# A change to a kernel

A Trainium2 kernel in raw Bass. Each change is traced through the code before it is run; then its result is given, and at the end why.

## The inputs

From the reference program:

~~~python
D_MODEL = 1024
BATCH = 1
SEQ = 512
DEPTH = 1
N_META = 16
SB_BLOCK = 128
PAD = SB_BLOCK - N_META
SB_HEADS = 8
SB_HEAD_DIM = 64
SB_WIDTH = SB_HEADS * SB_HEAD_DIM
DN_HEADS = 8
DN_HEAD_DIM = 64
DN_WIDTH = DN_HEADS * DN_HEAD_DIM
DN_CONV = 4
DN_CHUNK = 64
PEER_HEADS = 8
PEER_N_KEYS = 128
PEER_N_EXPERTS = PEER_N_KEYS * PEER_N_KEYS
PEER_QUERY_DIM = 256
PEER_HALF = PEER_QUERY_DIM // 2
PEER_TOPK = 16
PEER_TOKEN_BLOCK = 256
EPS = 1e-6
IN_SPLITS = [SB_WIDTH, SB_WIDTH, SB_WIDTH, 3 * DN_WIDTH, DN_WIDTH, DN_HEADS, DN_HEADS, D_MODEL, D_MODEL]
IN_COLS = sum(IN_SPLITS)
kernel_name = "hybrid_stickbreak_gdn_peer_block"
_drawn_inputs = setup_inputs
def setup_inputs(seed: int = 0) -> dict:
    key = jax.random.key(seed)
    ks = jax.random.split(key, 20)
    f32 = jnp.float32
    def nrm(k, shape, s):
        return jax.random.normal(k, shape, f32) * s
    dt = jnp.exp(jax.random.uniform(ks[8], (DEPTH, DN_HEADS), f32, np.log(1e-3), np.log(1e-1)))
    return {
        "x": nrm(ks[0], (BATCH, SEQ, D_MODEL), 1.0),
        "meta_tokens": nrm(ks[1], (N_META, D_MODEL), 1.0),
        "norm1_g": 1.0 + nrm(ks[2], (DEPTH, D_MODEL), 0.02),
        "w_in": nrm(ks[3], (DEPTH, D_MODEL, IN_COLS), D_MODEL ** -0.5),
        "sb_q_norm_g": 1.0 + nrm(ks[4], (DEPTH, SB_HEAD_DIM), 0.02),
        "sb_k_norm_g": 1.0 + nrm(ks[5], (DEPTH, SB_HEAD_DIM), 0.02),
        "dn_conv_w": nrm(ks[6], (DEPTH, DN_CONV, 3 * DN_WIDTH), DN_CONV ** -0.5),
        "dn_a_log": jnp.log(jax.random.uniform(ks[7], (DEPTH, DN_HEADS), f32, 1.0, 16.0)),
        "dn_dt_bias": dt + jnp.log(-jnp.expm1(-dt)),
        "dn_out_norm_g": 1.0 + nrm(ks[9], (DEPTH, DN_HEAD_DIM), 0.02),
        "w_sb_out": nrm(ks[10], (DEPTH, SB_WIDTH, D_MODEL), SB_WIDTH ** -0.5),
        "w_dn_out": nrm(ks[11], (DEPTH, DN_WIDTH, D_MODEL), DN_WIDTH ** -0.5),
        "w_o": nrm(ks[12], (DEPTH, D_MODEL, D_MODEL), D_MODEL ** -0.5),
        "norm2_g": 1.0 + nrm(ks[13], (DEPTH, D_MODEL), 0.02),
        "peer_w_q": nrm(ks[14], (DEPTH, D_MODEL, PEER_HEADS * PEER_QUERY_DIM), D_MODEL ** -0.5),
        "peer_sub_keys": nrm(ks[15], (DEPTH, 2, PEER_N_KEYS, PEER_HALF), PEER_HALF ** -0.5),
        "peer_u": nrm(ks[16], (DEPTH, PEER_N_EXPERTS, D_MODEL), D_MODEL ** -0.5),
        "peer_v": nrm(ks[17], (DEPTH, PEER_N_EXPERTS, D_MODEL), 0.5),
    }
def setup_inputs(seed=0):
    import zlib
    import numpy as np
    out = dict(_drawn_inputs(seed))
    spreads = {}
    factors = {'sb_q_norm_g': 4.344, 'sb_k_norm_g': 4.16, 'dn_out_norm_g': 2.833}
    for name, (base, spread) in spreads.items():
        noise = np.random.default_rng([zlib.crc32(name.encode()), seed]).standard_normal(out[name].shape)
        drawn = base * np.exp(spread * noise) if base else spread * noise
        out[name] = __import__('jax').numpy.asarray(drawn.astype(out[name].dtype))
    for name, factor in factors.items():
        out[name] = (out[name] * factor).astype(out[name].dtype)
    return out
~~~

## The kernel

This version passes the check below. Parts that the changes do not touch are left out, as marked.

~~~python
import itertools
import math
from contextlib import ExitStack
import concourse.bass as bass
from concourse import mybir
ALU = mybir.AluOpType
ACT = mybir.ActivationFunctionType
F32 = mybir.dt.float32
F32R = mybir.dt.float32r
F16 = mybir.dt.float16
U32 = mybir.dt.uint32
AX_X = mybir.AxisListType.X
P = 128
D = 1024
DC = D // P
META = 16
SEQ = 512
TOK = META + SEQ
NT = SEQ // P
HEADS = 8
HD = 64
# ... lines 22 to 24 left out
TOPK = 16
HK = HEADS * TOPK
LEVELS = 7
# ... lines 28 to 31 left out
def both(ap, count):
    p, w = ap.shape
    return ap.rearrange("p (a w) -> p a w", a=1).broadcast_to([p, count, w])
# ... lines 35 to 40 left out
    def wait(self):
        self.eng.wait_ge(self.sem, self.base + self.count)
# ... lines 43 to 45 left out
def products(nc, out, stationary, moving, first, last):
    (sh, sl), (mh, ml) = stationary, moving
    nc.tensor.matmul(out, sh, mh, start=first, stop=False)
    nc.tensor.matmul(out, sh, ml, start=False, stop=False)
    return nc.tensor.matmul(out, sl, mh, start=False, stop=last)
def constants(nc, ctx, c):
    sb = c["sb"]
    for name in ("ones", "negones", "ident", "tri", "neglow", "blocks", "strict"):
# ... lines 54 to 60 left out
MID = TOK // 2
# ... lines 62 to 81 left out
def last_in_banks(j):
    return max([b for b in range(j) if set(chunk_banks(b)) & set(chunk_banks(j))], default=None)
ATT = [(e, kb) for e in range(2) for kb in range(NT, -1, -1)]
# ... lines 85 to 90 stand in the diff
    UNITS += [("z", _a + 2)] if _a + 2 < len(ATT) else []
    UNITS += [("soft", _a + 1)] if _a + 1 < len(ATT) else []
UNITS += [("level", 6), ("pv", 0), ("pv", 1), ("products", 6)]
A_OFF = {4: 0, 3: 128, 2: 384, 1: 768, 0: 1280}
# ... lines 95 to 97 left out
class Plan:
    def __init__(self):
        room = [("start", 8), ("sums", 4), ("grow1", 3), ("sums2", 4), ("grow2", 3), ("grow3", 3), ("grow4", 3),
                ("turned", 6)]
        room += [(("kk", n), 2) for n in range(NT + 1)] + [("inverse0", 4)]
        for u, (unit, a) in enumerate(UNITS):
            room += [(("level", a), 2)] if unit == "level" else []
            room += [(("unit", u), 1 if unit == "cum" and UNITS[u + 1][0] == "z" else 0)]
# ... lines 106 to 111 left out
        for at, (i, name, count) in enumerate(order):
# ... lines 113 to 133 left out
def front(nc, c, ap, gates_dram, mixed_dram):
    with ExitStack() as own:
        sb = lambda name, shape, dt=F32: c["sb"](own, name, shape, dt)
        sem = lambda name: own.enter_context(nc.semaphore(name))
        def in_place(name, low_name, shape):
            with ExitStack() as raw:
                whole = c["sb"](raw, name, shape)
            return whole, sb(low_name, shape, F32R)
        c["levels"], c["iota_int"] = sb("levels", [P, LEVELS, P]), sb("iota_int", [P, P], mybir.dt.int32)
# ... lines 143 to 180 left out
        qd = sb("q_decayed", [P, NT + 1, P])
        egr = sb("exp_g_row", [P, NT + 1, P])
        kbg, ktl, vb = (sb(name, [P, NT + 1, P]) for name in ("kbg", "k_tail", "v_beta"))
# ... lines 184 to 192 stand in the diff
        vns = dead[:, 2 * SEQ:2 * SEQ + (NT + 1) * P].rearrange("p (n t) -> p n t", t=P)
        bank = own.enter_context(nc.psum_tensor("psB", [P, 8, 512], F32))
        names = """consts_ready levels_set iota_set gain_scaled x_hi x_lo squared square_used sums_ready sums_done
# ... lines 196 to 200 left out
            first_level qd_ready level_ready xt_ready x_transposed x_ready y_ready y_copied x_products x_updated wt_ready
# ... lines 202 to 204 left out
        S = {name: sem(name) for name in names}
# ... lines 206 to 214 left out
        gq, gk, gdn = small[:, 16:17], small[:, 17:18], small[:, 18:19]
        a_log, dt_bias = small[:, 0:8], small[:, 8:16]
        g, beta, G, neg_beta_exp, tail, last_g = (scalars[:, k, :, :] for k in range(6))
# ... lines 218 to 224 stand in the diff
                   z_masked=8, later_ready=8, cumulated=10, att_exp=10, att_masked=8, att_out=1, att_stored=1,
                   o_normed=1, o_final=1, state_blank=1, att_inputs=1, state_decayed=1)
        inc = lambda ins, name, by=1: ins.then_inc(S[name], by)
        def waiter(eng, i):
            def wait(name, k):
                eng.wait_ge(S[name], i * PER[name] + k)
# ... lines 231 to 235 left out
        def y_bank(t):
            return 2 if t % 2 else 4
        def v_bank(n):
            return 5 if n % 2 else 2
        def half_cols(ap, a, odd):
# ... lines 241 to 246 stand in the diff
            return scalars[0:rows, kind, n, 2 * i:2 * i + 2]
        def split_at(eng, part, i, name):
            for j in PLAN.split.get((i, name), ()):
                part(j)
# ... lines 251 to 293 left out
        def _(pool):
            turn = Turn(pool, pool_steps)
            for name, value in (("eps", EPS), ("ones", 1.0), ("negones", -1.0), ("ident", 0.0), ("tri", 1.0),
                                ("neglow", -1.0), ("blocks", 0.0), ("strict", 1.0)):
                turn(pool.memset(c[name][:, :], value))
            turn(pool.iota(c["iota_int"][:, :], [[1, P]], base=0, channel_multiplier=0))
            turn.wait()
            turn.then(pool.memset(c["blocks"][0:HD, 0:HD], 1.0))
            turn.then(pool.memset(c["blocks"][HD:P, HD:P], 1.0))
# ... lines 303 to 305 left out
            turn(select(c["ident"][:, :], ALU.not_equal, 1.0, 0, [[-1, P]], 1))
            turn(select(c["tri"][:, :], ALU.is_ge, 0.0, 0, [[1, P]], -1))
            turn(select(c["strict"][:, :], ALU.is_gt, 0.0, 0, [[1, P]], -1))
            turn(select(c["neglow"][:, :], ALU.is_ge, 0.0, 0, [[-1, P]], 1))
            turn.wait()
            inc(nc.gpsimd.nop(), "consts_ready")
# ... lines 312 to 316 left out
            turn.then(pool.memset(c["levels"][:, :, :], 0.0))
            for l in range(LEVELS):
                h = 1 << l
                nb = P // (2 * h)
# ... lines 321 to 327 stand in the diff
                        for n in range(n0, n1):
                            last = nc.gpsimd.tensor_tensor(
                                rows_in[0:rows, n, slot:slot + 2, 0:cols], both(c[mask][0:rows, 0:cols], 2),
                                pair_scalar(kind, i, rows, n).rearrange("p (e a) -> p e a", a=1).broadcast_to(
                                    [rows, 2, cols]), ALU.mult)
# ... lines 333 to 335 left out
            for i in range(PAIRS):
                wait = waiter(pool, i)
                for n in range(NT + 1):
                    r = tile_rows(n)
                    wait("decay_beta", n + 1)
                    part = decays[0:r, n, :, 1, 0:r]
                    inc(nc.gpsimd.affine_select(out=part, in_=part, compare_op=ALU.is_ge, fill=0.0, base=0,
                                                pattern=[[0, 2], [1, r]], channel_multiplier=-1), "decay_masked")
                def level(l):
                    for n in range(NT + 1):
# ... lines 346 to 359 stand in the diff
                        q0 = first_query(kb)
                        d = DIAG.index((e, kb))
                        wait("z_soft", a + 1)
# ... lines 363 to 373 left out
                    if unit == "cum":
# ... lines 375 to 378 left out
                        part = a_[:, e, A_OFF[kb]:A_OFF[kb] + P]
                        inc(nc.gpsimd.affine_select(out=part, in_=part, compare_op=ALU.is_gt, fill=0.0, base=0,
# ... lines 381 to 384 left out
        def _(act):
            turn = Turn(act, act_steps)
            def hi(j):
# ... lines 388 to 391 left out
                inc(nc.scalar.activation(ring_h[:, r, :, :], ring[:, r, :, :], ACT.Copy), "w_hi")
            nc.scalar.preload_act_table_set("natural_log_exp_and_others")
            for k in range(DC):
# ... lines 395 to 397 left out
                inc(nc.scalar.activation(xh[:, k, :], x[:, k, :], ACT.Copy, scale=c["gains"][:, k:k + 1]), "x_hi")
# ... lines 399 to 432 left out
            for i in range(PAIRS):
# ... lines 434 to 453 left out
                inc(nc.scalar.activation(sq[:, 0, META:], qz[:, 0, :], ACT.Square), "squares")
# ... lines 455 to 475 left out
                for n in range(NT + 1):
                    r = tile_rows(n)
                    wait("decay_arg", n + 1)
                    if n > 0:
                        for e in range(2):
                            h = slice(e * HD, (e + 1) * HD)
                            last = nc.scalar.activation(egr[h, n, :], bank[h, grow_bank(n), e * P:(e + 1) * P], ACT.Exp)
                        inc(last, "row_exp")
                    part = decays[0:r, n, :, 1, 0:r]
                    inc(nc.scalar.activation(part, part, ACT.Exp), "decay_exp")
                    if n >= 2:
                        split(f"grow{n}")
                split("turned")
                for n in range(NT + 1):
                    split("kk", n)
# ... lines 491 to 498 stand in the diff
                        for n in range(NT + 1):
                            if (a, n) not in STEP_TILES:
# ... lines 501 to 508 stand in the diff
                        r, q0 = tile_rows(kb), first_query(kb)
                        part = az[0:r, a % 2, q0:]
                        if a == 0:
# ... lines 512 to 515 left out
                        turn.then(nc.scalar.activation(part, bank[0:r, a % 2, q0:], ACT.Abs))
                        turn.then(nc.scalar.activation(part, part, ACT.Exp, scale=-1.0))
                        inc(nc.scalar.activation(part, part, ACT.Ln, bias=c["ones"][0:r, 0:1]), "z_ln")
                    elif unit == "cum":
# ... lines 520 to 524 left out
                    split("unit", u)
                wait("wt_ready", 1)
                inc(nc.scalar.activation(wt[:, 1:, :], bank[:, 4, :].rearrange("p (n c) -> p n c", c=P), ACT.Copy),
                    "wt_copied")
                split("wt")
                for n in range(NT + 1):
                    r = tile_rows(n)
                    wait("v_new_ready", n + 1)
                    inc(nc.scalar.activation(vns[0:r, n, :], bank[0:r, v_bank(n), 0:P], ACT.Copy), "v_new_copied")
# ... lines 534 to 538 left out
                inc(nc.scalar.activation(rt[:, 0, 0:SEQ], bank[:, 3, :], ACT.Ln, bias=c["eps"][:, :],
                                         scale=1.0 / HD), "o_log")
# ... lines 541 to 544 left out
        def _(dve):
            turn = Turn(dve, dve_steps)
# ... lines 547 to 551 left out
            def take(j):
# ... lines 553 to 555 left out
                if kind in PROJ_ROWS:
# ... lines 557 to 559 left out
                    halves = lambda row: row.rearrange("p (s t) -> p s t", s=2)
# ... lines 561 to 574 left out
            def convolve(i, ws):
                done = {}
                for j in range(3, -1, -1):
                    for w in ws:
                        raw, s = proj[:, w + 1, :], 3 - j
                        tap = c["conv_w"][:, w, i, j:j + 1]
                        if s == 0:
                            dve.wait_ge(S["w_taken"], CHUNKS.index((("dq", "dk", "dv")[w], i)) + 1)
# ... lines 583 to 650 left out
            for i in range(PAIRS):
# ... lines 652 to 691 left out
                dve.wait_ge(S["w_taken"], CHUNKS.index(("q", i)) + 1)
# ... lines 693 to 699 left out
                nc.vector.scalar_tensor_tensor(out=kq[:, 1:, 1, :], in0=tiles(act_[:, 0, META:]), scalar=HD ** -0.5,
                                               in1=tiles(rt[:, 2, META:]), op0=ALU.mult, op1=ALU.mult)
                nc.vector.tensor_tensor(kq[:, 1:, 0, :], tiles(act_[:, 1, META:]), tiles(rt[:, 3, META:]), ALU.mult)
                inc(nc.vector.tensor_tensor(kq[:, 0, 0, 0:META], act_[:, 1, 0:META], rt[:, 3, 0:META], ALU.mult),
# ... lines 704 to 714 left out
                for out, src, kind in ((kbg, 4, 3), (ktl, 4, 4), (vb, 2, 1)):
                    nc.vector.tensor_tensor(
                        out[:, 1:, :].rearrange("p n (e d) -> p n e d", e=2),
                        bank[:, src, :].rearrange("p (n e d) -> p n e d", e=2, d=HD),
                        scalars[:, kind, 1:, 2 * i:2 * i + 2].rearrange("p n (e a) -> p n e a", a=1).broadcast_to(
                            [P, NT, 2, HD]), ALU.mult)
                for out, src, kind in ((ktl, 0, 4), (vb, P, 1)):
                    last = nc.vector.tensor_tensor(
                        out[0:META, 0, :].rearrange("p (e d) -> p e d", e=2),
                        bank[0:META, 5, src:src + P].rearrange("p (e d) -> p e d", e=2),
                        pair_scalar(kind, i, META, 0).rearrange("p (e a) -> p e a", a=1).broadcast_to([META, 2, HD]),
                        ALU.mult)
                inc(last, "kv_ready")
                at("turned")
                for n in range(NT + 1):
# ... lines 730 to 732 left out
                    inc(nc.vector.tensor_tensor(
                        mtat[0:r, n, :, 0:w, 0:r],
                        bank[0:r, kk_bank(n):kk_bank(n) + 2, 0:w * r].rearrange("p e (w c) -> p e w c", w=w),
                        decays[0:r, n, :, 0:w, 0:r], ALU.mult), "kk_used")
                    at("kk", n)
# ... lines 738 to 750 stand in the diff
                        for n in range(NT + 1):
# ... lines 752 to 764 stand in the diff
                    elif unit == "soft":
                        e, kb = ATT[a]
                        r, q0 = tile_rows(kb), first_query(kb)
# ... lines 768 to 773 left out
                    elif unit == "pv" and a == 1:
# ... lines 775 to 778 left out
                    at("unit", u)
                wait("x_updated", len(STEP_TILES))
                for e in range(2):
                    last = nc.vector.memset(bank[e * HD:(e + 1) * HD, 3, (1 - e) * HD:(2 - e) * HD], 0.0)
# ... lines 783 to 810 left out
        def _(pe):
            mm = nc.tensor.matmul
# ... lines 813 to 828 left out
            def v_step(t, n, k):
                lo_col = 0 if n == 0 else tile_cols(n)[0]
                tokens = tuple(part[:, k, lo_col:lo_col + P] for part in (xh, xl))
                for s in range(2):
                    cols = slice(s * MID, (s + 1) * MID)
# ... lines 834 to 871 left out
            for i in range(PAIRS):
                wait = waiter(pe, i)
                half = lambda e: slice(e * HD, (e + 1) * HD)
# ... lines 875 to 885 left out
                def grow(n):
# ... lines 887 to 889 left out
                    inc(mm(bank[:, grow_bank(n), 0:4 * r].rearrange("p (k c) -> p k c", k=4), c["ones"][0:r, :],
# ... lines 891 to 909 left out
                for n in range(1, NT + 1):
                    lo, hi = tile_cols(n)
                    nc.tensor.transpose(bank[:, 4, (n - 1) * P:n * P], kq[:, n, 0, :], c["ident"][:, :])
                    nc.tensor.transpose(bank[:, 2, (n - 1) * P:n * P], act_[:, 2, lo:hi], c["ident"][:, :])
                nc.tensor.transpose(bank[0:META, 5, 0:P], kq[:, 0, 0, 0:META], c["ident"][:, :])
                inc(nc.tensor.transpose(bank[0:META, 5, P:2 * P], act_[:, 2, 0:META], c["ident"][:, :]), "transposed")
                fill("turned")
                wait("kv_ready", 1)
                for n in range(NT + 1):
# ... lines 919 to 921 left out
                    for e in range(2):
                        last = mm(bank[0:r, kk_bank(n) + e, 0:w * r].rearrange("p (w c) -> p w c", w=w),
                                  kq[half(e), n, 0, 0:r], kq[half(e), n, 0:w, 0:r], start=True, stop=True)
                    inc(last, "kk")
                    fill("kk", n)
                for n in range(NT + 1):
                    r = tile_rows(n)
                    if n >= 2:
# ... lines 930 to 936 stand in the diff
                for u, (unit, a) in enumerate(UNITS):
                    tiles = [n for n in range(NT + 1) if (a, n) in STEP_TILES]
# ... lines 939 to 954 stand in the diff
                    elif unit == "products":
                        for n in tiles:
                            t, r = STEP_TILES.index((a, n)), tile_rows(n)
# ... lines 958 to 972 stand in the diff
                        r, q0 = tile_rows(kb), first_query(kb)
                        lo, hi = tile_cols(kb)
                        if a == 0:
# ... lines 976 to 978 left out
                        inc(mm(bank[0:r, a % 2, q0:], kn[half(e), lo:hi], qn[half(e), q0:], start=True, stop=False,
                               skip_group_check=True), "z_scores")
                    elif unit == "cum":
                        e, kb = ATT[a]
                        r, q0 = tile_rows(kb), first_query(kb)
                        if kb:
                            wait("z_masked", DIAG.index((e, kb)) + 1)
                        else:
                            wait("z_soft", a + 1)
                        last = mm(bank[0:r, a % 2, q0:], c["neglow"][0:r, 0:r], sp_[0:r, a % 2, q0:], start=False,
                                  stop=kb == NT, skip_group_check=True)
                        if kb < NT:
                            later = q0 + P if kb else 0
                            wait("later_ready", DIAG.index(ATT[a - 1]) + 1)
                            last = mm(bank[0:r, a % 2, later:], c["negones"][:, 0:r], acc[:, (a - 1) % 2, later:],
                                      start=False, stop=True, skip_group_check=True)
                        inc(last, "cumulated")
                    elif unit == "pv":
# ... lines 997 to 999 left out
                        for kb in range(NT + 1):
                            r, q0 = tile_rows(kb), first_query(kb)
                            last = mm(bank[half(e), 0, q0:], v[0:r, kb, i * P + e * HD:i * P + (e + 1) * HD],
                                      a_[0:r, e, A_OFF[kb]:A_OFF[kb] + SEQ - q0], start=kb == 0, stop=kb == NT)
                        if e == 1:
                            inc(last, "att_out")
                    fill("unit", u)
# ... lines 1007 to 1013 stand in the diff
                def corrected_values(n):
                    r = tile_rows(n)
# ... lines 1016 to 1022 stand in the diff
                corrected_values(0)
                for n in range(NT + 1):
                    r = tile_rows(n)
                    if n:
# ... lines 1027 to 1030 left out
                        inc(mm(bank[:, v_bank(n), 0:P], wt[:, n, :], state[:, n, :], start=False, stop=True,
                               skip_group_check=True), "v_new_ready")
                        mm(bank[:, 1, (n - 1) * P:n * P], state[:, n, :], qd[:, n, :], start=True, stop=False,
# ... lines 1034 to 1038 left out
                    if n < NT:
                        if n == 0:
                            wait("state_blank", 1)
                        for e in range(2):
                            last = mm(bank[half(e), 3, half(e)], ktl[0:r, n, half(e)], vns[0:r, n, half(e)], start=True,
                                      stop=True)
                        inc(last, "state_product")
                    if n:
                        for e in range(2):
                            last = mm(bank[half(e), 1, (n - 1) * P:n * P], vns[:, n, half(e)], mtat[:, n, e, 1, :],
# ... lines 1049 to 1053 left out
                inc(mm(bank[:, 3, :], c["blocks"][:, :], sq[:, 0, 0:SEQ], start=True, stop=True), "o_sum")
# ... lines 1055 to 1059 left out
MANY = SEQ - FEW
# ... lines 1061 to 1066 left out
BLOCK = 64
# ... lines 1068 to 1070 left out
STORED = (BLOCKS - KEPT) * BLOCK
GATE_CHUNKS = 4
STORES = [len(range(b, BLOCKS - KEPT, 2)) for b in range(2)]
HALF_ROWS = KEYS * BLOCK
# ... lines 1075 to 1078 left out
def back(nc, c, ap, mix_gates, mixed, acts_dram, gates_dram, out):
    R = 4
    N = KEYS
    u_rows, v_dram = ap["peer_u_rows"], ap["peer_v"]
    with ExitStack() as own:
        sb = lambda name, shape, dt=F32: c["sb"](own, name, shape, dt)
# ... lines 1085 to 1105 left out
        mh, ml = (sb(name, [P, 2, SEQ], F32R)[:, :, 0:MANY] for name in ("w_hi", "w_lo"))
# ... lines 1107 to 1116 left out
        cols = sb("hot_cols", [P, 4, SEQ], F16)
# ... lines 1118 to 1137 left out
        whole = shared[:, at:at + P]
        rows = [shared[:, b * HALF_ROWS:(b + 1) * HALF_ROWS].rearrange("p (j t) -> p j t", t=BLOCK) for b in range(2)]
# ... lines 1140 to 1166 left out
        S = {n: sem("e_" + n) for n in names}
        block = own.enter_context(nc.Block())
        @block.sync
        def _(sp):
# ... lines 1171 to 1188 left out
            def store_rows(b):
                sp.wait_ge(S["gates_moved"], 2 * PER_BLOCK * (b + 1))
                sp.dma_start(gates_dram[:, b, :, :], rows[b % 2]).then_inc(rows_stored[b % 2], 16)
            def load_gates(p):
                j, slot = chunk_at(p), p // GATE_CHUNKS % 2
                sp.dma_start(gates_in[:, slot, :, :, :], gates_dram[:, :, j:j + GATE_CHUNKS, :]).then_inc(
# ... lines 1195 to 1231 left out
        def _(act):
            def hi(s):
# ... lines 1234 to 1236 left out
                nc.scalar.activation(wh[:, s % R, :], raw[:, s % R, :], ACT.Copy).then_inc(S["hi_done"], 1)
            def mixed_row(k):
                act.wait_ge(mixed_loaded[k], 16)
                nc.scalar.activation(oh[:, k, :], mixer_out[:, k, :], ACT.Copy).then_inc(S["mixed_hi"], 1)
            def mix_row(m):
                act.wait_ge(S["mix_ready"], m + 1)
                nc.scalar.activation(mh_[:, m, :], parts[:, m % 2, 0, :], ACT.Copy).then_inc(S["mix_hi"], 1)
            def square(m):
# ... lines 1245 to 1249 left out
                nc.scalar.activation(oh[:, m, :], h[:, m, :], ACT.Copy, scale=gain2(m)).then_inc(S["hg_hi"], 1)
            def normed_row(k):
                act.wait_ge(S["x_normed"], k + 1)
                nc.scalar.activation(xh[:, k, :], normed[:, k % 2, FEW:], ACT.Copy).then_inc(S["x_hi"], 1)
            def store_scores(q):
                act.wait_ge(S["scored"], q + 1)
                nc.scalar.activation(scores[:, :, q, :], ps[:, 4 + q % 2, :].rearrange("p (t k) -> p t k", k=KEYS),
                                     ACT.Copy).then_inc(S["score_stored"], 1)
# ... lines 1258 to 1275 left out
            def split_w(j):
# ... lines 1277 to 1281 left out
                nc.scalar.activation(mh[:, j % 2, :], acts[:, j % R, :], ACT.Copy).then_inc(S["w_hi_done"], 1)
# ... lines 1283 to 1332 left out
        def _(pool):
# ... lines 1334 to 1340 left out
            def low(s):
                pool.wait_ge(S["lo_done"], s)
                pool.wait_ge(S["hi_done"], s + 1)
                nc.gpsimd.tensor_tensor(wl[:, s % R, :], raw[:, s % R, :], wh[:, s % R, :].bitcast(F32),
                                        ALU.subtract).then_inc(S["lo_done"], 1)
# ... lines 1346 to 1351 left out
            for m in range(DC):
                if m >= 2:
                    pool.wait_ge(S["h_ready"], m - 1)
                pool.dma_start(x[:, m % 2, :], ap["xT"][m][:, META:]).then_inc(x_loaded[m % 2], 16)
# ... lines 1356 to 1372 left out
        def _(dve):
            v = nc.vector
            def low(s):
                dve.wait_ge(S["hi_done"], s + 1)
                v.tensor_tensor(wl[:, s % R, :], raw[:, s % R, :], wh[:, s % R, :].bitcast(F32),
                                ALU.subtract).then_inc(S["lo_done"], 1)
            def mixed_row(k):
                dve.wait_ge(S["mixed_hi"], k + 1)
                v.tensor_tensor(ol[:, k, :], mixer_out[:, k, :], oh[:, k, :].bitcast(F32),
                                ALU.subtract).then_inc(S["mixed_lo"], 1)
            def mix_row(m):
                dve.wait_ge(S["mix_hi"], m + 1)
                v.tensor_tensor(ml_[:, m, :], parts[:, m % 2, 0, :], mh_[:, m, :].bitcast(F32),
                                ALU.subtract).then_inc(S["mix_lo"], 1)
# ... lines 1387 to 1395 left out
            def residual(m):
# ... lines 1397 to 1403 left out
                v.scalar_tensor_tensor(out=ol[:, m, :], in0=h[:, m, :], scalar=gain2(m), in1=oh[:, m, :].bitcast(F32),
                                       op0=ALU.mult, op1=ALU.subtract).then_inc(S["hg_lo"], 1)
# ... lines 1406 to 1416 left out
            def norm_low(k):
                dve.wait_ge(S["x_hi"], k + 1)
                v.tensor_tensor(xl[:, k, :], normed[:, k % 2, FEW:], xh[:, k, :].bitcast(F32),
                                ALU.subtract).then_inc(S["x_lo"], 1)
# ... lines 1421 to 1451 left out
            def take(i):
                dve.wait_ge(S["turned"], i)
# ... lines 1454 to 1457 left out
                v.tensor_tensor(cols[:, 3, tokens], whole, cols[:, 2, tokens], ALU.subtract).then_inc(S["taken"], 1)
                dve.wait_ge(S["taken"], i)
            def route(i):
# ... lines 1461 to 1463 left out
                halves = [(hh, k) for hh in range(HEADS) for k in range(2)]
# ... lines 1465 to 1478 left out
                for a, rows_, cols_ in CORNERS:
                    part = [P, HEADS, rows_, cols_]
# ... lines 1481 to 1492 left out
                v.tensor_tensor(gate, top, top[:, :, 0:1].broadcast_to([P, HEADS, TOPK]),
                                ALU.subtract).then_inc(S["shifted"], 1)
# ... lines 1495 to 1501 left out
                flat = lambda ap: ap.rearrange("p (h k) -> p h k", k=TOPK)
# ... lines 1503 to 1529 left out
            def few_next():
                n = next(few)
                r, turn, _ = seats[n]
# ... lines 1533 to 1535 left out
                dve.wait_ge(gathered[r], 16 * turn)
# ... lines 1537 to 1563 left out
            def weigh(p):
# ... lines 1565 to 1572 left out
                part = acts[:, p % R, 0:STORED].rearrange("p (b t) -> p b t", t=BLOCK)
                v.tensor_tensor(part, part, gates_in[:, p // GATE_CHUNKS % 2, :, j % GATE_CHUNKS, :], ALU.mult)
                part = acts[:, p % R, STORED:].rearrange("p (b t) -> p b t", t=BLOCK)
                v.tensor_tensor(part, part, kept[:, :, j, :], ALU.mult).then_inc(S["weighted"], 1)
            def low_w(j):
                dve.wait_ge(S["w_hi_done"], j + 1)
                v.tensor_tensor(ml[:, j % 2, :], acts[:, j % R, :], mh[:, j % 2, :].bitcast(F32),
                                ALU.subtract).then_inc(S["w_lo_done"], 1)
# ... lines 1581 to 1643 left out
        def _(pe):
# ... lines 1645 to 1692 left out
            def turn_rows(k):
                pe.wait_ge(S["x_normed"], k + 1)
                nc.tensor.matmul(ps[:, ROW_BANK + k // 4, (k % 4) * P:(k % 4 + 1) * P], normed[:, k % 2, 0:FEW],
                                 c["ident"][:, :], start=True, stop=True).then_inc(S["rows_turned"], 1)
            def activations(j):
# ... lines 1698 to 1702 left out
                for k in range(DC):
                    cols = slice(k * P, (k + 1) * P)
# ... lines 1705 to 1707 left out
            def turn(i):
                pe.wait_ge(S["picked_ready"], i + 1)
                if i >= 2:
                    pe.wait_ge(S["taken"], i - 1)
                for k in range(3):
                    last = nc.tensor.transpose(ps[:, TURN_BANK, k * P:(k + 1) * P], picked[:, k, :], c["ident"][:, :])
                last.then_inc(S["turned"], 1)
# ... lines 1715 to 1727 left out
            def outputs(j):
                pe.wait_ge(S["lo_done"], V + j + 1)
                pe.wait_ge(S["w_lo_done"], j + 1)
                for m in range(DC):
# ... lines 1732 to 1737 left out
                    cols = slice(m * P, (m + 1) * P)
# ... lines 1739 to 1743 left out
                        nc.tensor.matmul(ps[:, m, 0:FEW], few_y[:, m * P:(m + 1) * P], c["ident"][:, :], start=False,
                                         stop=True, skip_group_check=True).then_inc(S["y_done"], 1)
# ... lines 1746 to 1767 left out
def build(nc, ap, out):
# ... lines 1769 to 1771 left out
    acts = nc.dram_tensor("expert_acts", (KEYS, KEYS, MANY), F32).ap()
    with ExitStack() as ctx:
        c = {"sb": lambda own, name, shape, dt=F32: own.enter_context(nc.sbuf_tensor(name, shape, dt))}
# ... lines 1775 to 1789 left out
def layouts(inputs):
# ... lines 1791 to 1793 left out
    def chunks(m):
        rows, cols = m.shape
# ... lines 1796 to 1830 left out
~~~

## The check

Each version is built for the chip and then run in the instruction-level simulator with its race detector on. The run must end, and the outputs must be finite and agree with the reference within bounds. A version can fail by a data race, a semaphore race, a deadlock, NaN or inf, wrong values, a read of memory that it has not written, or a refusal by the build. The simulator fills memory that was never written with NaN and refuses most reads of bytes that still belong to an earlier tile. The race detector takes semaphore waits and drains, with what follows from them, as order. Queue order serves between TensorE's matmuls and transposes, except in the row-tile case below; on another engine it does not order a compute instruction's write after an earlier compute instruction's read, whatever the distance. It also counts as data races, when nothing orders them, two engines on one PSUM bank and 32-partition quadrant, reads included; two matmuls from different row tiles of one tiling mode into one bank and quadrant; and two Pool instructions in which different Q7 cores both read or both write the same 16 partitions, the cores being counted from each operand's start partition. A wait on an engine's compute instruction covers its earlier compute instructions. Most reads of SBUF or PSUM bytes last written under another tensor's name are refused, padding included.

## Change 1, to the kernel above

~~~diff
--- before.py
+++ after.py
@@ -85,6 +85,7 @@
 DIAG = [x for x in ATT if x[1] > 0]
 LEVEL_TILES = [(l, n) for l in range(LEVELS) for n in range(NT + 1) if n > 0 or l < 4]
 STEP_TILES = [x for x in LEVEL_TILES if x[0] > 0]
+MASKED_TILES = [x for x in STEP_TILES if x[0] < LEVELS - 1]
 UNITS = [("z", 0), ("z", 1), ("soft", 0)]
 for _a in range(len(ATT)):
     UNITS += [("products" if _a % 2 else "level", _a // 2 + 1), ("cum", _a)]
@@ -184,9 +185,12 @@
         rows_in = sb("rows_in", [P, NT + 1, 4, P])
         decays = sb("decays", [P, NT + 1, 2, 2, P])
         mtat = sb("mtat", [P, NT + 1, 2, 2, P])
-        ml = sb("level_mt", [P, 2, NT + 1, 2, P])
-        xx = sb("inverse", [P, NT + 1, 2, 2, P])
-        ys = sb("y", [P, NT + 1, 2, P])
+        mtc, levels_c = sb("mt_blocks", [P, NT + 1, 2, HD]), sb("level_blocks", [P, LEVELS, HD])
+        ml = sb("level_mt", [P, 2, NT + 1, 2, HD])
+        x0 = sb("inverse", [P, NT + 1, 2, 2, HD])
+        xt = sb("inverse_t", [P, NT + 1, 2, P])
+        pt = sb("packed_t", [P, NT + 1, 2 * HD])
+        yp, ys0 = sb("y", [P, NT + 1, 2, 2, HD // 2]), sb("y_meta", [P, 2, META])
         wt = egr
         dead = decays[:, :, :, :, :].rearrange("p n e w t -> p (n e w t)")
         az = dead[:, 0:2 * SEQ].rearrange("p (s t) -> p s t", t=SEQ)
@@ -218,7 +222,7 @@
         PER = dict(convolved=3, silued=3, squares=4, norm_sums=4, logs=4, roots=4,
                    qk_ready=1, transposed=1, kv_ready=1, rows_ready=1, grown=5, decay_arg=5, decay_beta=5,
                    row_exp=4, decay_exp=5, decay_masked=5, kk=5, kk_used=5, first_level=5, qd_ready=1,
-                   level_ready=len(STEP_TILES), xt_ready=5, x_transposed=5, x_ready=5, y_ready=len(STEP_TILES),
+                   level_ready=len(MASKED_TILES), xt_ready=5, x_transposed=5, x_ready=5, y_ready=len(STEP_TILES),
                    y_copied=len(STEP_TILES), x_products=len(STEP_TILES), x_updated=len(STEP_TILES), wt_ready=1,
                    wt_copied=1, v_new_ready=5, v_new_copied=5, o_ready=1, state_product=4, state_ready=4, o_copied=1,
                    o_squared=1, o_sum=1, o_log=1, o_root=1, z_ready=1, z_scores=10, z_ln=10, z_soft=10,
@@ -241,6 +245,10 @@
             lead = " ".join("pqr"[:len(ap.shape) - 1])
             ap = ap.rearrange(f"{lead} (k two b) -> {lead} k two b", two=2, b=1 << a)
             return ap[:, :, odd, :] if len(lead) == 1 else ap[:, :, :, odd, :]
+        halves = [slice(0, HD), slice(HD, P)]
+        flat = lambda ap: ap.rearrange("p a b -> p (a b)")
+        def slot(n, w, r):
+            return x0[0:r, n, 0, :, 0:r] if w == 0 else xt[0:r, n, :, 0:r]
         def last_level(l, n):
             return l == LEVELS - 1 or (n == 0 and l == 3)
         def pair_scalar(kind, i, rows, n):
@@ -321,7 +329,12 @@
                 part = c["levels"][:, l, :].rearrange("p (b t w) -> p b t w", t=2, w=h)[:, :, 1, :]
                 turn.then(select(part, ALU.is_gt, 1.0, 0, [[2 * h, nb], [0, h]], -1))
                 turn(select(part, ALU.is_gt, 0.0, h, [[2 * h, nb], [0, h]], -1))
+            turn(pool.memset(yp[:, :, :, :, :], 0.0))
             turn.wait()
+            for rows in halves:
+                turn(pool.tensor_copy(levels_c[rows, :, :], c["levels"][rows, :, rows]))
+            turn.wait()
+            inc(nc.gpsimd.nop(), "levels_set")
             def grow_operands(i):
                 for slot, mask, kind in ((0, "tri", 0), (2, "ident", 1)):
                     for rows, cols, n0, n1 in ((P, P, 1, NT + 1), (META, META, 0, 1)):
@@ -346,14 +359,15 @@
                         if (l, n) not in LEVEL_TILES:
                             continue
                         r = tile_rows(n)
+                        cols = min(r, HD)
                         wait("xt_ready", n + 1)
                         if l >= 3:
                             wait("y_ready", STEP_TILES.index((l - 2, n)) + 1)
-                        inc(nc.gpsimd.tensor_tensor(ml[0:r, l % 2, n, :, 0:r], mtat[0:r, n, :, 0, 0:r],
-                                                    both(c["levels"][0:r, l, 0:r], 2), ALU.mult), "level_ready")
+                        inc(nc.gpsimd.tensor_tensor(ml[0:r, l % 2, n, :, 0:cols], mtc[0:r, n, :, 0:cols],
+                                                    both(levels_c[0:r, l, 0:cols], 2), ALU.mult), "level_ready")
                 level(1)
                 for unit, a in UNITS:
-                    if unit == "level" and a + 1 < LEVELS:
+                    if unit == "level" and a + 1 < LEVELS - 1:
                         level(a + 1)
                     if unit == "soft" and ATT[a][1] > 0:
                         e, kb = ATT[a]
@@ -491,8 +505,12 @@
                 for n in range(NT + 1):
                     r = tile_rows(n)
                     wait("x_transposed", n + 1)
-                    inc(nc.scalar.activation(xx[0:r, n, :, 0, 0:r], bank[0:r, y_bank(n), 0:2 * r].rearrange(
-                        "p (e c) -> p e c", e=2), ACT.Copy), "x_ready")
+                    if n == 0:
+                        into, turned = slot(0, 0, META), bank[0:r, y_bank(n), 0:2 * r].rearrange("p (e c) -> p e c", e=2)
+                    else:
+                        into = x0[:, n, :, :, :].rearrange("p b e c -> p e b c")
+                        turned = bank[:, y_bank(n), 0:2 * P].rearrange("p (e b c) -> p e b c", e=2, b=2)
+                    inc(nc.scalar.activation(into, turned, ACT.Copy), "x_ready")
                 split("inverse0")
                 for u, (unit, a) in enumerate(UNITS):
                     if unit == "level":
@@ -501,8 +519,23 @@
                                 continue
                             t, r = STEP_TILES.index((a, n)), tile_rows(n)
                             wait("y_ready", t + 1)
-                            inc(nc.scalar.activation(ys[0:r, n, :, 0:r], bank[0:r, y_bank(t), 0:2 * r].rearrange(
-                                "p (e c) -> p e c", e=2), ACT.Copy), "y_copied")
+                            y = bank[:, y_bank(t), 0:P]
+                            turned = bank[:, y_bank(t), P:4 * P].rearrange("p (b q) -> p b q", b=2)[:, :, 0:HD]
+                            whole = bank[:, 3 if t % 2 else 5, 2 * P:3 * P]
+                            if n == 0:
+                                last = nc.scalar.activation(ys0[0:r, :, :], y[0:r, 0:2 * r].rearrange(
+                                    "p (e c) -> p e c", e=2), ACT.Copy)
+                            elif a < LEVELS - 1:
+                                nc.scalar.activation(pt[:, n, :].rearrange("p (b c) -> p b c", b=2), turned, ACT.Copy)
+                                for e, rows in enumerate(halves):
+                                    last = nc.scalar.activation(yp[rows, n, e, :, :], y.rearrange(
+                                        "p (b e q) -> p b e q", b=2, e=2)[rows, :, e, :], ACT.Copy)
+                            else:
+                                for rows in halves:
+                                    nc.scalar.activation(xt[rows, n, :, rows], whole[rows, :].rearrange(
+                                        "p (e c) -> p e c", e=2), ACT.Copy)
+                                last = nc.scalar.activation(pt[halves[1], n, :], y[halves[1], :], ACT.Copy)
+                            inc(last, "y_copied")
                         split("level", a)
                     elif unit == "z":
                         e, kb = ATT[a]
@@ -738,13 +771,17 @@
                 for n in range(NT + 1):
                     r = tile_rows(n)
                     wait("kk_used", n + 1)
-                    inc(nc.vector.tensor_tensor(ml[0:r, 0, n, :, 0:r], mtat[0:r, n, :, 0, 0:r],
+                    for rows in halves if n else [slice(0, META)]:
+                        nc.vector.tensor_copy(mtc[rows, n, :, 0:rows.stop - rows.start], mtat[rows, n, :, 0, rows])
+                    if n == 0 and i == 0:
+                        dve.wait_ge(S["levels_set"], 1)
+                    inc(nc.vector.tensor_tensor(xt[0:r, n, :, 0:r], mtat[0:r, n, :, 0, 0:r],
                                                 both(c["levels"][0:r, 0, 0:r], 2), ALU.mult), "first_level")
                 for n in range(NT + 1):
                     r = tile_rows(n)
                     wait("first_level", n + 1)
-                    inc(nc.vector.tensor_tensor(xx[0:r, n, :, 1, 0:r], both(c["ident"][0:r, 0:r], 2),
-                                                ml[0:r, 0, n, :, 0:r], ALU.subtract), "xt_ready")
+                    inc(nc.vector.tensor_tensor(xt[0:r, n, :, 0:r], both(c["ident"][0:r, 0:r], 2),
+                                                xt[0:r, n, :, 0:r], ALU.subtract), "xt_ready")
                 at("inverse0")
                 for u, (unit, a) in enumerate(UNITS):
                     if unit == "products":
@@ -752,13 +789,21 @@
                             if (a, n) not in STEP_TILES:
                                 continue
                             t, r = STEP_TILES.index((a, n)), tile_rows(n)
-                            w0 = 1 if last_level(a, n) else 0
+                            made = bank[:, 3 if t % 2 else 5, 0:P]
                             wait("x_products", t + 1)
-                            for w in range(w0, 2):
-                                part = half_cols(xx[0:r, n, :, w, 0:r], a, w)
-                                last = nc.vector.tensor_tensor(part, part, bank[
-                                    0:r, 3 if t % 2 else 5, w * r:(w + 1) * r].rearrange(
+                            if n == 0:
+                                for w in range(1 if last_level(a, n) else 0, 2):
+                                    part = half_cols(slot(0, w, r), a, w)
+                                    last = nc.vector.tensor_tensor(part, part, made[0:r, w * r:(w + 1) * r].rearrange(
                                         "p (e k b) -> p e k b", e=2, b=1 << a), ALU.subtract)
+                            elif a < LEVELS - 1:
+                                for b, rows in enumerate(halves):
+                                    part = half_cols(x0[rows, n, b, :, :], a, 0)
+                                    last = nc.vector.tensor_tensor(part, part, made.rearrange(
+                                        "p (e b k h) -> p e b k h", e=2, b=2, h=1 << a)[rows, :, b, :, :], ALU.subtract)
+                            else:
+                                last = nc.vector.tensor_scalar(xt[halves[0], n, :, halves[1]], made[halves[0], :].rearrange(
+                                    "p (e c) -> p e c", e=2), -1.0, None, ALU.mult)
                             inc(last, "x_updated")
                     elif unit == "level":
                         at("level", a)
@@ -930,7 +975,7 @@
                         wait("x_ready", n - 1)
                     wait("xt_ready", n + 1)
                     for e in range(2):
-                        last = nc.tensor.transpose(bank[0:r, y_bank(n), e * r:(e + 1) * r], xx[0:r, n, e, 1, 0:r],
+                        last = nc.tensor.transpose(bank[0:r, y_bank(n), e * r:(e + 1) * r], xt[0:r, n, e, 0:r],
                                                    c["ident"][0:r, 0:r])
                     inc(last, "x_transposed")
                 fill("inverse0")
@@ -939,16 +984,35 @@
                     if unit == "level":
                         for n in tiles:
                             t, r = STEP_TILES.index((a, n)), tile_rows(n)
-                            wait("level_ready", STEP_TILES.index((a, n)) + 1)
+                            if a < LEVELS - 1:
+                                wait("level_ready", MASKED_TILES.index((a, n)) + 1)
                             if a == 1:
                                 wait("x_ready", NT + 1)
                             else:
                                 wait("x_updated", STEP_TILES.index((a - 1, n)) + 1)
                             if t >= 2:
                                 wait("y_copied", t - 1)
-                            for e in range(2):
-                                last = mm(bank[0:r, y_bank(t), e * r:(e + 1) * r], ml[0:r, a % 2, n, e, 0:r],
-                                          xx[0:r, n, e, 0, 0:r], start=True, stop=True)
+                            y = bank[:, y_bank(t), 0:P]
+                            whole = bank[:, 3 if t % 2 else 5, 2 * P:3 * P]
+                            if n == 0:
+                                for e in range(2):
+                                    last = mm(y[0:r, e * r:(e + 1) * r], ml[0:r, a % 2, n, e, 0:r], x0[0:r, n, 0, e, 0:r],
+                                              start=True, stop=True)
+                            elif a < LEVELS - 1:
+                                for b in range(2):
+                                    nc.tensor.transpose(bank[:, y_bank(t), (1 + b) * P:(2 + b) * P], flat(x0[:, n, b, :, :]),
+                                                        c["ident"][:, :])
+                                last = mm(y.rearrange("p (k h) -> p k h", h=1 << a), flat(ml[:, a % 2, n, :, :]),
+                                          half_cols(x0[:, n, :, :, :].rearrange("p b e c -> p (b e c)"), a, 0),
+                                          start=True, stop=True)
+                            else:
+                                for e in range(2):
+                                    for b, rows in enumerate(halves):
+                                        mm(whole[rows, halves[e]], x0[rows, n, b, e, :], c["ident"][rows, rows],
+                                           start=True, stop=True)
+                                for e in range(2):
+                                    last = mm(y[halves[1], halves[e]], mtat[halves[0], n, e, 0, halves[1]],
+                                              x0[halves[0], n, 0, e, :], start=True, stop=True)
                             inc(last, "y_ready")
                             if n == tiles[1]:
                                 fill("level", a)
@@ -958,15 +1022,21 @@
                             wait("y_copied", t + 1)
                             if t >= 2:
                                 wait("x_updated", t - 1)
-                            for e in range(2):
-                                b = 3 if t % 2 else 5
-                                blocks = lambda w: bank[0:r, b, (2 * w + e) * r // 2:(2 * w + e + 1) * r // 2].rearrange(
+                            made = bank[:, 3 if t % 2 else 5, 0:P]
+                            for e in range(2 if n == 0 else 0):
+                                blocks = lambda w: made[0:r, (2 * w + e) * r // 2:(2 * w + e + 1) * r // 2].rearrange(
                                     "p (k b) -> p k b", b=1 << a)
                                 if not last_level(a, n):
-                                    mm(blocks(0), xx[0:r, n, e, 1, 0:r], half_cols(ys[0:r, n, e, 0:r], a, 0), start=True,
-                                       stop=True)
-                                last = mm(blocks(1), ys[0:r, n, e, 0:r], half_cols(xx[0:r, n, e, 1, 0:r], a, 1), start=True,
+                                    mm(blocks(0), xt[0:r, n, e, 0:r], half_cols(ys0[0:r, e, :], a, 0), start=True, stop=True)
+                                last = mm(blocks(1), ys0[0:r, e, :], half_cols(xt[0:r, n, e, 0:r], a, 1), start=True,
                                           stop=True)
+                            if n and a < LEVELS - 1:
+                                last = mm(made, pt[:, n, :], yp[:, n, :, :, :].rearrange("p e b q -> p (e b q)"),
+                                          start=True, stop=True)
+                            elif n:
+                                for e in range(2):
+                                    last = mm(made[halves[0], halves[e]], pt[halves[1], n, halves[e]],
+                                              xt[halves[1], n, e, halves[1]], start=True, stop=True)
                             inc(last, "x_products")
                     elif unit == "z":
                         e, kb = ATT[a]
@@ -1007,7 +1077,7 @@
                 wait("x_updated", len(STEP_TILES))
                 for n in range(1, NT + 1):
                     for e in range(2):
-                        last = mm(bank[half(e), 4, (n - 1) * P:n * P], kbg[:, n, half(e)], xx[:, n, e, 1, :], start=True,
+                        last = mm(bank[half(e), 4, (n - 1) * P:n * P], kbg[:, n, half(e)], xt[:, n, e, :], start=True,
                                   stop=True)
                 inc(last, "wt_ready")
                 fill("wt")
@@ -1016,7 +1086,7 @@
                     if n >= 2:
                         wait("v_new_copied", n - 1)
                     for e in range(2):
-                        last = mm(bank[0:r, v_bank(n), half(e)], xx[0:r, n, e, 1, 0:r], vb[0:r, n, half(e)], start=e == 0,
+                        last = mm(bank[0:r, v_bank(n), half(e)], xt[0:r, n, e, 0:r], vb[0:r, n, half(e)], start=e == 0,
                                   stop=n == 0, skip_group_check=True)
                     if n == 0:
                         inc(last, "v_new_ready")
~~~

### Trace

1. The hunks in order.
- `MASKED_TILES`: the steps with level below 6; levels 1–3 have 5 tiles each and levels 4–5 have 4, so 23 entries against 27 in `STEP_TILES`.
- Buffers: `xx` and `ys` go; `mtc`, `levels_c`, `x0`, `xt`, `pt`, `yp`, `ys0` come; `ml` halves.
- `PER["level_ready"]` becomes 23.
- Helpers `halves`, `flat`, `slot`.
- Pool set-up: memset of `yp`, copies into `levels_c`, an increment of `levels_set`.
- Pool `level`: reads `mtc` and `levels_c`, stops at level 5.
- ACT `x_ready`: writes `x0` from `y_bank(n)`.
- ACT `level`: reads `y`, `turned`, `whole` (bank 3 or 5), writes `ys0`, `pt`, `yp`, `xt`.
- DVE first level: copies `mtat` into `mtc`, waits on `levels_set`, works in `xt`.
- DVE `products`: updates `x0` or `xt` from `made`.
- PE transposes read `xt`.
- PE `level`: transposes, a packed matmul, and a level-6 branch into `whole` and `y`.
- PE `products`: matmuls into `made`.
- The last two hunks read `xt` for `xx[..., 1, ...]`.

2. Space, in fp32 per partition. Removed: `ml` 2560, `xx` 2560, `ys` 1280, total 6400. Added: 640 + 448 + 1280 + 1280 + 1280 + 640 + 640 + 32 = 6240. SBUF use shrinks by 640 bytes.

3. `level_ready`. Pool runs `level(1)`, then `level(a + 1)` while `a + 1 < 6`, so levels 2–5: 5+5+5+4+4 = 23 increments, equal to `PER`. PE waits `MASKED_TILES.index((a, n)) + 1`: 1 at (1,0), 16 at (4,1), 23 at (5,4), and skips the wait at level 6. The counts agree for every pair `i`.

4. `levels_set`. The name already stands in `names`. The hunk adds `inc(nc.gpsimd.nop(), "levels_set")` behind `turn.wait()`, the form of `consts_ready`. Could a second increment exist, so that `wait_ge(S["levels_set"], 1)` is met by either? The diff removes none, and the context after the old `turn.wait()` goes straight to `def grow_operands`. Lines 312–316 are left out, so no finding rests on them. The copies `levels_c[rows] <- c["levels"][rows, :, rows]` start both operands at the same partition, 0 and then 64, and the two instructions touch different partitions.

5. `mtc`. DVE writes it before `first_level` of the same tile, and `xt_ready` comes later on DVE. Pool waits `xt_ready` n+1, which covers the earlier copies. For n = 0 the copy writes rows 0:16, columns 0:16, and Pool reads `cols = min(16, 64) = 16`, the same region. The in-place subtract on `xt` stands behind `wait("first_level", n + 1)`.

6. `yp` and `pt`, levels 1–5. ACT writes `yp[rows, n, e]` for `e, rows in enumerate(halves)`; the blocks with rows of the other half keep the memset zeros, so the product reads written bytes only. PE transposes fill columns 128:256 and 256:384 of `y_bank(t)`. `turned` spans 128:512 split by b into 192 each, cut to 64: columns 128:192 and 320:384. Transposing `x0[:, n, b]` gives partitions (e, c) and the tile's rows as columns; block 0 needs rows 0:64 (columns 128:192) and block 1 rows 64:128 (256+64 = 320:384). Both ranges are written and are the intended ones. The transposes and the packed matmul all use 128 rows, one row tile. Reuse: at t = 6, (2,1), PE has waited `x_updated` of (1,1), which follows `x_products` of (1,1), so the earlier readers of `pt[:, 1]` and `yp[:, 1]` are done before ACT, gated by `y_ready`, rewrites them.

7. Level 6 on PE: t = 23..26 for n = 1..4, `whole` in bank 3, 5, 3, 5, columns 256:384. The loop issues four matmuls for t = 23:
- e=0, b=0: operands on partitions 0:64, output partitions 0:64, columns 256:320.
- e=0, b=1: operands on 64:128, output 64:128.
- e=1, b=0 and b=1 likewise at columns 320:384.
Two row tiles write one bank with no wait. Do they share a quadrant? The Trainium skill, "TensorE: Matmul & The Clock Gate", states that the row position follows the operands' start partition and the column position the output's. Row tile 0 writes quadrants 0–1 and row tile 64 quadrants 2–3, so they never meet. The two following matmuls, `y[halves[1], halves[e]]`, use row tile 0 into bank 2 or 4, quadrants 2–3, and `whole` is not in those banks.

8. Level-6 products: `mm(made[halves[0], halves[e]], pt[halves[1], ...], xt[halves[1], ...])` is row tile 64 into bank 3 or 5, quadrants 0–1, which row tile 0 wrote in step 7. Is there a wait between them? Between `level` 6 and `products` 6 stand the two `pv` units. For t = 23 PE waits `y_copied` 24, which follows `y_ready` 24 and so covers the `whole` matmuls of t = 23 only. Those of t = 25 write the same bank 3, quadrants 0–1, from row tile 0, and were issued earlier. Their `y_ready` 26 is not implied by `y_copied` 24. The waits of `pv` are in lines 997–999, left out; `pv` reads `a_`, last produced by the `cum` of a = 9, which precedes `level` 6 in `UNITS`, so its data needs give no wait on the level-6 copies.

9. The same gap across engines. ACT at t = 25 reads `whole` in bank 3, all four quadrants, after `y_ready` 26. PE's product for t = 23 writes bank 3 after `y_copied` 24 and `x_updated` 22. DVE then reads `made` in bank 3 after `x_products` 24. No printed wait places ACT's t = 25 read before either. The Trainium skill, "PSUM — Partial Sum Buffer", states that two engines on one bank and quadrant collide even at different columns, reads included.

10. Earlier still, at `level` 6 itself. `UNITS` ends its loop with `("products", 5), ("cum", 9)`, then `("level", 6)`. Products 5 are t = 19..22 in banks 3, 5, 3, 5, and DVE reads `made` for each. PE at t = 23 waits `x_updated` of (5,1), index 19, value 20, and `y_copied` 22. It then writes `whole` in bank 3. DVE's read for t = 21, bank 3, increments `x_updated` to 22. Does `cum` 9 close it? It waits `z_soft` 10 and `later_ready`; `("soft", 9)` was queued at a = 8, ahead of `("products", 5)` on DVE, so it covers none of those updates. `y_copied` 22 concerns level 5 copies, before products 5. The PE write to bank 3, columns 256:384, is therefore unordered against DVE's read of bank 3, columns 0:128, at t = 21; t = 24 repeats this in bank 5 against t = 22, having waited only for value 21. The waits inside `fill("unit", u)` are left out.

11. Within level 6, PE writes `whole` for t = 25 after `y_copied` 24, so ACT's read at t = 23 is done; that pair is closed.

12. Weighing. Counts, shapes, space and written regions hold on the printed lines, and nothing points to a hang. The new use of banks 3 and 5 in the `level` unit carries only the waits meant for banks 2 and 4. The first fault expected is step 10, PE writing bank 3 against DVE's read in pair 0; steps 8 and 9 follow. The missing order holds on every schedule unless an unseen wait in `fill` closes all three. The forecast is a PSUM bank data race.

Verdict before the run: it fails with a data race (chance of passing: 7 in 100).

### Result

The version failed with a data race.

~~~text
PsumBankConflict: PSUM bank conflict (core 0): DVE READ(psB) and the earlier PE WRITE(psB) both use PSUM bank 3, partitions 0-31, and nothing orders them: the earlier instruction is PE instruction #910 and engine DVE is only synchronized with PE instructions through #904.
Prior Instruction I-4543 :  PE Matmult out=[dt.float32@psB_set+1856:[[4096, 64], [1, 64]]] in=[dt.float32@ident_set:[[128, 64], [1, 64]], dt.float32@inverse_set+320:[[1280, 64], [1, 64]]] start_tensor_calc=True stop_tensor_calc=True tile_size=(64, 64) tile_position=(0, 0) 
Current Instruction I-2500 : DVE TensorTensor wait:S[x_products]>=22 out=[dt.float32@inverse_set+768:[[1280, 64], [64, 2], [1, 32]]] in=[dt.float32@inverse_set+768:[[1280, 64], [64, 2], [1, 32]], dt.float32@psB_set+1536:[[4096, 64], [64, 2], [1, 32]]] op=AluOpType.subtract 
~~~

## Trying a fix

Step 10 found this: PE #910 writes `whole` for t = 23 (psB+1856, bank 3, column 320), while DVE's subtract at t = 21 (`x_products` 22) reads that bank. Level 6 must wait for all `x_updated` of level 5; products 6, per steps 8–9, for every `y_copied`.

~~~diff
--- before.py
+++ after.py
@@ -990,5 +990,5 @@
                                 wait("x_ready", NT + 1)
                             else:
-                                wait("x_updated", STEP_TILES.index((a - 1, n)) + 1)
+                                wait("x_updated", STEP_TILES.index((a - 1, NT if a == LEVELS - 1 else n)) + 1)
                             if t >= 2:
                                 wait("y_copied", t - 1)
@@ -1020,5 +1020,5 @@
                         for n in tiles:
                             t, r = STEP_TILES.index((a, n)), tile_rows(n)
-                            wait("y_copied", t + 1)
+                            wait("y_copied", len(STEP_TILES) if a == LEVELS - 1 else t + 1)
                             if t >= 2:
                                 wait("x_updated", t - 1)
~~~

At level 6 PE now waits for `x_updated` 23, so DVE has left banks 3 and 5. At products 6 it waits for `y_copied` 27, which covers ACT's reads and the earlier row tile's writes. Both counts come from units queued earlier, so no cycle is expected; increments and space stay the same. The remaining risk is a later fault that the race hid, in values or in left-out lines. A pass is likely. Chance of passing: 82 in 100.

The patched version passed the check.

The run confirms that both waits together pass the check; neither was tried alone, and the patched version was not run on a chip. They cure the fault by order and keep the packing. "Level 6 must wait for all `x_updated` of level 5" and "for every `y_copied`" overstate t = 23: in bank 3 it needs 22 and 26, but waits for 23 and 27.

## Why change 1 failed

The deciding rule is in the check and in the Trainium skill, "PSUM — Partial Sum Buffer": two engines on one bank and quadrant collide even at disjoint columns. By that page a chip would raise `PSUM_COLLISION` and the read could return wrong data if the two overlap (not run). Before the change, `level` wrote only banks 2 and 4, under `wait("y_copied", t - 1)`; the step products in banks 3 and 5 came after `wait("x_updated", t - 1)`.

The trace in hindsight. The forecast was right. Step 10 decided it: it named the bank, the PE write of `whole` and DVE's read at t = 21. It rested on left-out waits in `fill("unit", u)`; the result shows that they give no order for this pair. Step 8 also leaned on left-out lines, and step 4 left lines 312–316 open; the patched version keeps the `levels_set` lines and passes. The faults forecast in steps 8 and 9 were not reported, so the runs do not show whether the second wait was needed; in the patched version the wait for the last `y_copied` orders both.

To carry over. When a change places a new matmul output in spare columns of a PSUM bank that another stage uses, list every access to that bank and quadrant by another engine or from another row tile, and check that waits place each one before or after the new write and its reads; free columns give no safety.
